# A change to a kernel

A Trainium2 kernel in raw Bass. Each change is traced through the code before it is run; then its result is given, and at the end why.

## The inputs

From the reference program:

~~~python
D_MODEL = 1024
BATCH = 1
SEQ = 256
DEPTH = 1
D_MIX = D_MODEL
HEAD_DIM = 64
NSA_HEADS = 8
NSA_KV_HEADS = 2
NSA_WIDTH = NSA_HEADS * HEAD_DIM
KV_W = NSA_KV_HEADS * HEAD_DIM
CONV_GROUPS = 8
CONV_WIDTH = D_MIX - NSA_WIDTH
CONV_K = 3
CMP_BLK = 32
CMP_STRIDE = 16
SEL_BLK = 64
SEL_TOPN = 8
WINDOW = 512
Q_BLK = 64
FORCE_SCORE = 1e4
REL_BUCKETS = 32
REL_MAX_DIST = 128
PEER_HEADS = 8
PEER_NKEYS = 128
PEER_EXPERTS = PEER_NKEYS * PEER_NKEYS
PEER_QDIM = 128
PEER_TOPK = 16
PEER_CHUNK = 128
EPS = 1e-6
IN_SIZES = (NSA_WIDTH, KV_W, KV_W, KV_W, KV_W, KV_W, KV_W, NSA_HEADS * 3,
            CONV_WIDTH, CONV_WIDTH, CONV_WIDTH)
IN_COLS = sum(IN_SIZES)
SPLIT_POINTS = tuple(int(v) for v in np.cumsum(IN_SIZES)[:-1])
ATT_HEADS = 8
ATT_HEAD_DIM = 128
ATT_WIDTH = ATT_HEADS * ATT_HEAD_DIM
MOBA_BLOCK = 256
MOBA_TOPK = 3
Q_CHUNK = 128
ROPE_THETA = 500000.0
ROPE_DIM = ATT_HEAD_DIM // 4
GDN_HEADS = 8
GDN_KDIM = 128
GDN_VDIM = 128
GDN_KWIDTH = GDN_HEADS * GDN_KDIM
def setup_inputs(seed=0):
    out = dict(first_inputs(seed))
    for name, value in second_inputs(seed + 1).items():
        if name != "x":
            out[name + "_2"] = value
    return out
def setup_inputs(seed=0):
    import zlib
    import numpy as np
    out = dict(_drawn_inputs(seed))
    spreads = {}
    factors = {'ln_ffn_g': 2.837, 'cmp_pe_k': 8.0, 'norm_attn_g': 3.153, 'norm_conv_g': 3.226}
    for name, (base, spread) in spreads.items():
        noise = np.random.default_rng([zlib.crc32(name.encode()), seed]).standard_normal(out[name].shape)
        drawn = base * np.exp(spread * noise) if base else spread * noise
        out[name] = __import__('jax').numpy.asarray(drawn.astype(out[name].dtype))
    for name, factor in factors.items():
        out[name] = (out[name] * factor).astype(out[name].dtype)
    return out
~~~

## The kernel

This version passes the check below. Parts that the changes do not touch are left out, as marked.

~~~python
import itertools
import math
from contextlib import ExitStack
import numpy as np
import concourse.bass as bass
from concourse import mybir
F32 = mybir.dt.float32
U32 = mybir.dt.uint32
ALU = mybir.AluOpType
ACT = mybir.ActivationFunctionType
AX = mybir.AxisListType.X
MUL, ADD, SUB, MAX, MIN = ALU.mult, ALU.add, ALU.subtract, ALU.max, ALU.min
P, D, S = 128, 1024, 256
EPS = 1e-6
NEG = -1e30
LOW = -3.0e38
NSLOT = 4
# ... lines 18 to 23 left out
K_ID, K_ONE, K_UT, K_LV, K_NEG = 0, 128, 256, 384, 384 + 7 * 128
# ... lines 25 to 29 left out
K_FLIP = K_EPS + 1
K_END = K_FLIP + P
V_C, V_BMOD, V_LNM, V_LNF, V_NA, V_NC, V_CW = 0, 8, 56, 64, 72, 76, 80
# ... lines 33 to 39 stand in the diff
    "pe_route": ("qp_mm", "qf_mm", "h2_mm", "keys_mm", "kf_mm", "spread_mm"),
    "pe_proj": ("proj", "bd_mm"),
    "pe_turn": ("rope_mm", "craw_mm", "oaT_mm", "obT_mm", "mT_mm"),
    "pe_moba": ("ms_mm", "mt_mm", "mo_mm"),
# ... lines 44 to 50 stand in the diff
    "ve_attn": ("B", "s_add", "s_max", "wgt"),
    "ve_mix": ("z", "conv", "amix", "cmix", "x1_gate", "x1"),
    "ve_route": ("route", "at8", "gsub", "expert", "idx", "gsum", "gwp", "fold"),
# ... lines 54 to 88 left out
class Book:
    def __init__(self, make):
        self.make, self.sems, self.at, self.by = make, {}, {}, {}
# ... lines 92 to 95 left out
class Line:
    def __init__(self, book, eng, name, counting):
        self.book, self.eng, self.name, self.counting = book, eng, name, counting
        self.count, self.place, self.passed, self.seen = {}, 0, {}, {}
    def sig(self, name, *at):
        stage = STAGE.get(name, name)
        n = self.count[stage] = self.count.get(stage, 0) + 1
        self.place += 1
        sem = self.book.sem(stage)
        assert self.book.by.setdefault(stage, self.name) == self.name
        assert not self.counting or (name, *at) not in self.book.at
        self.book.at[(name, *at)] = sem, n, self.name, self.place
        return sem, 1
    def dma(self, name, *event):
        n = self.count[name] = self.count.get(name, 0) + 16
        sem = self.book.sem(name)
        self.book.at[event] = sem, n, None, 0
        return sem, 16
    def wait_ge(self, *events):
        for e in events:
            e = e if isinstance(e, tuple) else (e,)
            if e not in self.book.at and self.counting:
                continue
            sem, value, by, place = self.book.at[e]
            if self.passed.get(by, 0) >= place if by else self.seen.get(sem.name, 0) >= value:
                continue
            if by:
                self.passed[by] = place
# ... lines 124 to 130 stand in the diff
    + [("w_out", 0, 512), ("w_out", 512, 512), ("wq", 0, 512), ("wq", 512, 512)])
FRONT = len(SLABS)
CONV = (2, 0, 1)
ORDER = ([(key, n) for n in range(2) for key in "qk"] + [("v", 0), ("v", 1)] + [((j, 0), 0) for j in CONV] + [("za", 0), ("za", 1)]
# ... lines 135 to 138 left out
         + [(key, n) for k2 in (("ga", "ba"), ("gb", "bb")) for n in range(2) for key in k2] + [("o", 0), ("o", 1)])
COLUMN = {"q": 0, "k": 1024, "v": 2048, "za": 3072, "zb": 7168, "ga": 8208, "gb": 9232, "ba": 0, "bb": 0, "o": 0,
          **{(j, g): 4096 + 1024 * j for j in range(3) for g in range(2)}}
SLABS += [({"ba": "wba", "bb": "wbb", "o": "wo2"}.get(key, "w_in2"), COLUMN[key] + 512 * n, 512) for a in range(2) for key, n in ORDER[a]]
# ... lines 143 to 150 stand in the diff
PE_TIME = {"proj": 1.75, "beta": 1.4, "products": 2.6, "inv_t": 1.8, "norm_h": 1.8}
VE_TIME = {"x2_norm": 1.3, "x2_out": 1.3, "norm_h": 1.2, "decay": 3.5, "ms": 1.5, "conv_lo": 2.1, "conv_hi": 2.8, "conv_silu": 1.4,
           "l2_root": 1.6, "l2_spread": 1.4, "za_out": 1.4, "bb_out": 1.4, "dec": 2.1, "products": 2.9, "inv_start": 2.1, "inv_t": 1.7,
# ... lines 154 to 169 left out
        if key in ("q", "k"):
            return "qk_out", key, n
        if key in ("ga", "gb"):
            return "gate_out", key, n
        if key in ("v", "za", "zb", "ba", "bb"):
# ... lines 175 to 245 left out
    for key, n in (("ba", 0), ("ga", 1), ("ba", 1), ("gb", 0)):
# ... lines 247 to 256 left out
def loop_chores():
# ... lines 258 to 266 left out
        for _ in range(n):
# ... lines 268 to 332 left out
        for _ in range(3):
# ... lines 334 to 442 left out
    last = second_last()
    do("accumulate", *lag)
    norm, last = last[:10], last[10:]
# ... lines 446 to 450 left out
def build(nc, x, cst, oh, pc, cmpw, keysT, rel, rows, ab, w_mod, w_in, w_out, wq, puv,
          w_in2, wba, wbb, wo2, out, scr):
    ctx = ExitStack()
    with ctx:
        def sb(name, shape, dt=F32):
# ... lines 456 to 460 left out
        weights = {"w_mod": w_mod, "w_in": w_in, "w_out": w_out, "wq": wq, "w_in2": w_in2, "wba": wba, "wbb": wbb, "wo2": wo2}
        K = sb("K", [P, K_END])
        PV = sb("PV", [P, V_END])
        X = sb("X", [P, 2, D])
        hT = sb("hT", [P, 8, S])
        tok2 = sb("tok2", [P, 2, D])
# ... lines 467 to 469 left out
        W = sb("W", [P, NSLOT, 8, 512])
        AR = sb("AR", [P, NGB * D])
        st = sb("st", [P, 64])
        modc = sb("modc", [P, 40])
        mixT = sb("mixT", [P, 8, S])
        PT = sb("PT", [P, 2, 1024])
        junk = sb("junk", [P, D])
        RT = sb("RT", [P, 6 * 256])
# ... lines 478 to 494 left out
        ones = K[:, K_ONE:K_ONE + P]
# ... lines 496 to 499 left out
        def ar(at, n):
            return AR[:, at:at + n]
# ... lines 502 to 505 left out
        cw = ar(0, 2240)
        blk = ar(4288, 960).rearrange("p (v u g n) -> p v u g n", v=2, u=16, g=2)
# ... lines 508 to 515 left out
        qT = ar(10240, 4 * S).rearrange("p (j t) -> p j t", j=4)
        ksT = ar(11264, S)
        kwT = ar(11520, S)
        vtok = ar(11776, 512).rearrange("p (a r d) -> p a r d", a=2, r=2)
# ... lines 520 to 525 left out
        sh1, sc1, sh2, sc2, g2c = (modc[:, 8 * n:8 * n + 8] for n in range(5))
# ... lines 527 to 532 left out
        def half_buf(n):
            return hT[:, 2 * n:2 * n + 2, :].rearrange("p k t -> p (k t)")
        def Pb(u):
            a = UNITS[u][0]
            nk = 128 * (a + 1)
            src = ((tok2[:, 0, :], tok2[:, 1, :]) if u < 4 else (R_POST, R_LNF))[u % 2]
# ... lines 539 to 611 left out
        def earlier(j, n):
            at = 3 * n + CONV.index(j) - 1
            return (CONV[at % 3], at // 3) if at >= 0 else None
        def four(n):
            return slice(4 * n, 4 * n + 4)
        def cells(l):
            return (slice(0, 64), slice(64, 128)) if l < 6 else (slice(0, 128),)
        def mask(l):
            return K[:, K_LV + l * 128:K_LV + l * 128 + 128].unsqueeze(1).to_broadcast([P, 4, P])
        def h(k):
            return ("h_v" if k // 2 % 2 == 0 else "h_a", k)
        def hx(a, k):
# ... lines 624 to 631 stand in the diff
            freed = [[] for _ in range(8)]
            held = set()
            def take(use, *events):
                while rotation[0] % 8 in held:
                    rotation[0] += 1
                n = rotation[0] % 8
                rotation[0] += 1
                bank[use] = n
                old, freed[n] = freed[n], list(events)
                if not events:
                    held.add(n)
                return ps[n], old
            def drop(use, *events):
                freed[bank[use]] = list(events)
# ... lines 646 to 662 stand in the diff
            def bias_row():
# ... lines 664 to 689 stand in the diff
                        for n, a in enumerate(tiles):
                            c = kk * 256 + n * P
# ... lines 692 to 717 stand in the diff
                    pe.wait_ge(*old, "skew", "K")
                    mm(b[:, :], K[:, K_FLIP:K_FLIP + P], mixT[:, 2 * q:2 * q + 2, :].rearrange("p h j -> p (h j)"),
                       start=True, stop=True).then_inc(*pe.sig("flip", q))
            def window():
                b, old = take("kw", ("kwT",))
                pe.wait_ge(*old)
                feat(b, 0, S_KW, 0, hT, h_k).then_inc(*pe.sig("kw_mm"))
                b, old = take("vw", ("gts",))
                pe.wait_ge(*old)
                for a in range(2):
                    t = token(b, a * 256, S_KW, P, 152, hT, a, h_k)
                t.then_inc(*pe.sig("vw_mm"))
            def conv_project(n, j2):
# ... lines 731 to 734 left out
                t.then_inc(*pe.sig("cv_mm", n, j2))
            def compress(v):
                b, old = take(("cmp", v), ("gel", v))
                pe.wait_ge(*old, ("blk", v, 1), "cw")
                for u in range(16):
                    at = 64 + v * 1024 + u * 64
# ... lines 741 to 754 left out
            def cmp_s1(a):
                n = 7 if a == 0 else 15
                bs = [take(("cs", a, g)) for g in range(2)]
                for hd in range(8):
                    g, j = hd // 4, hd % 4
                    pe.wait_ge(*bs[g][1], ("qT", 1), "kcT")
# ... lines 761 to 784 left out
            def scores_mm(u):
# ... lines 786 to 788 left out
                for j0 in range(0, 4, per):
                    b, old = take(("sc", u, j0))
                    pe.wait_ge(*old, ("qT", 1), ("kwT" if r else "ksT",))
# ... lines 792 to 805 left out
            def pv(u):
                a, g, r = UNITS[u]
                for kt in range(a + 1):
                    pe.wait_ge(("PTt", u, kt), "vs", "vw")
# ... lines 810 to 812 left out
            def ones_sum(use, src, wait, done):
# ... lines 814 to 817 left out
                t.then_inc(*pe.sig("ones_mm", *use))
# ... lines 819 to 824 left out
            def gate1_rows():
                for n in range(2):
                    b, old = take(("g1", n), ("g1", n))
                    pe.wait_ge(*old, ("mods", 4 + n), "K")
                    mm(b[:, :], ones, sums[4 + n], start=True, stop=True).then_inc(*pe.sig("g1_mm", n))
# ... lines 830 to 841 left out
            def mod_cols(use, ms, n, freed):
# ... lines 843 to 949 left out
            def proj(a, key, n, k0, k1):
                use, i = ("proj", a, key, n), slab_of(a, key, n)
# ... lines 952 to 955 left out
                for k in range(k0, k1):
# ... lines 957 to 964 left out
                    src = {"ba": oaT, "bb": obT, "o": mT}.get(key, hb_T)[a]
# ... lines 966 to 988 left out
            def decay_sum(a):
                b, old = take(("G", a), ("G", a))
                pe.wait_ge(*old, ("decay", a))
                mm(b[:, 0:8], UT, gl[:, a, :], start=True, stop=True).then_inc(*pe.sig("G_mm", a))
# ... lines 993 to 1024 left out
            def l2_spread(a, n):
                for j in range(2):
                    b, old = take(("l2s", a, j, n), (("l2_q", "l2_k")[j], a, n))
                    pe.wait_ge(*old, ("l2_dg", a, j, n))
                    mm(b[:, :], ones, dgl[a][:, j, :], start=True, stop=True).then_inc(*pe.sig("l2_sp", a, j, n))
# ... lines 1030 to 1057 left out
            def product(use, l, lhsT, rhs, free, ready):
                b, old = take(use, free)
                pe.wait_ge(*old, *ready)
# ... lines 1061 to 1063 left out
                t.then_inc(*pe.sig("inv_mm", *use))
# ... lines 1065 to 1089 left out
            def read_out(a, g):
                b, old = take(("ob", a, g))
                pe.wait_ge(*old, ("vn", a, g), ("Q", a, g, 1), *([("qd", g), ("S1", g)] if a else []))
                for q in range(4):
                    if a:
                        mm(b[:, q * P:q * P + P], qk[a, g][:, q, 1, :], S1[:, 4 * g + q, :], start=True, stop=False)
                    t = mm(b[:, q * P:q * P + P], QT[a, g][:, q, :], vn[a, g][:, q, :], start=(a == 0), stop=True)
                t.then_inc(*pe.sig("ob_mm", a, g))
            def ob_turn(a, g):
                turned(("obT", a, g), [ob[a, g][:, q, :] for q in range(4)], [("on", a, g)],
                       ("obT", a, g)).then_inc(*pe.sig("obT_mm", a, g))
            def m_turn(a, n):
# ... lines 1102 to 1109 stand in the diff
            window()
            o_old = [take(("O", a))[1] for a in range(2)]
            conv_project(0, 0)
# ... lines 1113 to 1171 left out
        def vector(eng, ve):
            tt, ts, stt, ttr = eng.tensor_tensor, eng.tensor_scalar, eng.scalar_tensor_tensor, eng.tensor_tensor_reduce
            cp, red, rec = eng.tensor_copy, eng.tensor_reduce, eng.reciprocal
            vmax, vidx, vrep = eng.max, eng.max_index, eng.match_replace
            steps = [0]
            def of(*use):
                return ps[bank[use if len(use) > 1 else use[0]]]
            def link(ins):
# ... lines 1180 to 1189 stand in the diff
                ts(tok2[:, a, :], X[:, a, :], r, None, MUL).then_inc(*ve.sig("xb", a))
            def weighted_rows(i, o, c, *name):
                w = slab(i)
                ve.wait_ge(("w", i), "cs")
                t = link(ts(o, w[:, 0, c], cs[:, 0:1], None, MUL))
                for k in range(1, 8):
                    ve.wait_ge(t)
                    ins = stt(o, w[:, k, c], cs[:, k:k + 1], o, MUL, ADD)
                    if k < 7:
                        t = link(ins)
# ... lines 1200 to 1212 stand in the diff
                        src, dst = of(key, k2)[:, kk * 256:kk * 256 + n], hT[:, k, lo:lo + n]
                        if sh is None:
                            t = ts(dst, src, sc[:, k:k + 1], None, MUL)
                        else:
# ... lines 1217 to 1227 stand in the diff
                                   cw[r, at:at + 8].unsqueeze(2).to_broadcast([64, 8, 15]), ADD)
                    t.then_inc(*ve.sig("blk", v, o))
            def flip_bias():
                for q in range(4):
                    ve.wait_ge(("flip", q))
                    cp(B[:, 2 * q:2 * q + 2, :], of("flip", q)[:, :].rearrange("p (h j) -> p h j", h=2)).then_inc(*ve.sig("B", q))
# ... lines 1234 to 1262 left out
            def cmp_s2(a):
# ... lines 1264 to 1267 left out
                for g in range(2):
                    src = of("cs", a, g)[:, 0:64].rearrange("p (h n) -> p h n", h=4)[:, :, 0:n]
# ... lines 1270 to 1290 left out
            def gated(j2):
                ve.wait_ge(("cv_mm", 2, j2), ("ccT", j2))
                tt(z[:, 2 * j2:2 * j2 + 2, 2:S + 2], of("cv", 2, j2)[:, :].rearrange("p (j t) -> p j t", j=2),
                   ccT[:, 2 * j2:2 * j2 + 2, :], MUL).then_inc(*ve.sig("z", j2))
# ... lines 1295 to 1325 left out
            def gate1_rows():
                for n in range(2):
                    o = R_G1[:, n * 512:n * 512 + 512]
                    ve.wait_ge(("g1_mm", n), ("rows", 2))
                    tt(o, of("g1", n)[:, :], o, ADD).then_inc(*ve.sig("g1", n))
            def attn_add(a, n):
                c = slice(n * 512, n * 512 + 512)
                ve.wait_ge(("o_mm", a, n), ("g1", 1), ("aroot", a))
                tt(junk[:, c], of("o", a, n)[:, :], R_G1[:, c], MUL).then_inc(*ve.sig("x1_gate", a, n))
                ve.wait_ge(("x1_gate", a, n))
                tt(X[:, a, c], X[:, a, c], junk[:, c], ADD).then_inc(*ve.sig("x1", a, n))
            def q_norm1(a):
                ve.wait_ge(("x1", a, 1))
                ttr(junk[:, :], X[:, a, :], X[:, a, :], 1.0 / D, EPS, MUL, ADD, st[:, 12 + a:13 + a]).then_inc(*ve.sig("n2_sq", a))
            def mod2():
                ve.wait_ge(("mod_cols2", 0))
                tt(modc[:, 16:32], of("modc2")[:, 0:16], PV[:, V_BMOD + 24:V_BMOD + 40], ADD).then_inc(*ve.sig("mod2"))
                ve.wait_ge("mod2")
                stt(sc2, sc2, 1.0, PV[:, V_LNF:V_LNF + 8], ADD, MUL).then_inc(*ve.sig("mod2_sc"))
            def gate2():
                ve.wait_ge(("mod_cols2", 1))
                tt(g2c, of("modg")[:, 0:8], PV[:, V_BMOD + 40:V_BMOD + 48], ADD).then_inc(*ve.sig("g2c"))
# ... lines 1348 to 1364 left out
            def part(a, hd, c):
                use = ("kf", hd) if a == 0 and hd < 2 else ("ks", a, hd // 2)
# ... lines 1367 to 1634 left out
            def l2_spread(a, n):
                for j in range(2):
                    o = qk[a, n][:, :, 1 - j, :]
                    ve.wait_ge(("l2_sp", a, j, n))
                    stt(o, o, (0.5 * DK, 0.5)[j], heads(of("l2s", a, j, n)[:, :]), MUL, MUL).then_inc(*ve.sig(("l2_q", "l2_k")[j], a, n))
# ... lines 1640 to 1655 left out
            def bb_out(a, n):
                g, m = gs[a, "gb", n], mrg[a][:, n * 512:n * 512 + 512]
                ve.wait_ge(("proj", a, "bb", n), ("gs", a, "gb", n))
                stt(g, g, 1.0, of("proj", a, "bb", n)[:, :], ADD, MUL).then_inc(*ve.sig("mgb", a, "bb", n))
# ... lines 1660 to 1694 left out
            def masked(a, l, g):
                ve.wait_ge(("Q", a, g, 1), ("Tt", 0, a, g) if l == 1 else ("inv_mm", "X", l - 1, a, g))
# ... lines 1697 to 1706 left out
            def lessen(l, use, o):
                ve.wait_ge(("inv_mm", *use))
                src = of(*use)[:, :].rearrange("p (h i) -> p h i", h=4)
# ... lines 1710 to 1739 left out
            def finish(a):
                r = st[:, 18 + a:19 + a]
                ve.wait_ge(("end_sq", a, 1))
                tt(r, st[:, 22 + 2 * a:23 + 2 * a], st[:, 23 + 2 * a:24 + 2 * a], ADD).then_inc(*ve.sig("end_sum", a))
                o_gain(a, 1)
                ve.wait_ge(("end_root", a))
                t = link(rec(r, r))
                ve.wait_ge(t, ("end_mul", a, 1))
                for n in range(2):
# ... lines 1749 to 1771 stand in the diff
            mods(5)
            compress_k()
            compress_v()
            mods(6)
# ... lines 1776 to 1779 left out
            mods(7)
# ... lines 1781 to 1799 left out
            ts(gnh[:, :], PV[:, V_GN:V_GN + 1], 0.5, None, MUL).then_inc(*ve.sig("gnh"))
# ... lines 1801 to 1815 left out
        def scalar(eng, ac):
            act = eng.activation
            steps = [0]
            def of(*use):
                return ps[bank[use if len(use) > 1 else use[0]]]
# ... lines 1821 to 1824 left out
            def copy(dst, src, *name, **how):
                act(dst, src, ACT.Copy, **how).then_inc(*ac.sig(*name))
# ... lines 1827 to 1831 left out
            def mod_row(n):
                ac.wait_ge(("modr", n))
                copy(half_buf(n)[0:1, 0:256], of("modr", n)[0:1, 0:256], "mod_row", n)
            def evacuate(key, k2s, lo, n, sc, sh, ready, name):
                for k2 in k2s:
                    for kk in range(2):
                        k = 2 * k2 + kk
                        ac.wait_ge(("turn_h", key, k2), *ready)
                        src, dst = of(key, k2)[:, kk * 256:kk * 256 + n], hT[:, k, lo:lo + n]
                        if sh is None:
                            t = act(dst, src, ACT.Copy, scale=sc[:, k:k + 1])
                        else:
                            t = act(dst, src, ACT.Identity, scale=sc[:, k:k + 1], bias=sh[:, k:k + 1])
                        t.then_inc(*ac.sig(*name(k)))
            def queries(j2):
# ... lines 1847 to 1856 stand in the diff
                src = of("vw")[:, :].rearrange("p (a d) -> p a d", a=2)
                ac.wait_ge("vw_mm")
                copy(vtok[:, :, 1, :], src[:, :, 0:128], "vw")
                act(gts, src[:, :, 128:152], ACT.Sigmoid).then_inc(*ac.sig("gts"))
            def conv_project(n, j2):
                ac.wait_ge(("cv_mm", n, j2))
                copy((cbT, ccT)[n][:, 2 * j2:2 * j2 + 2, :], of("cv", n, j2)[:, :].rearrange("p (j t) -> p j t", j=2),
                     ("cbT", "ccT")[n], j2)
# ... lines 1865 to 1915 left out
            def weight(p, late):
                a, m = p // 64, p % 64
                hd = m // 8
                for g in range(2):
# ... lines 1920 to 1925 left out
                    ac.wait_ge(t, "fold", ("acc", p - 4, g) if p >= 4 else "mod2_sc", ("wgt", 7) if late else ("mod_cols2", 0))
# ... lines 1927 to 1931 left out
            def x2_square(a, n, k, src, wait):
                ac.wait_ge(wait, *squares[k], *([("acc", 127, 1)] if a else [("turn_h", ("hx", 1), 3), ("pv", 7)]))
                act(dump[a][:, 512 * k:512 * k + 512], src, ACT.Square,
                    accum_out=st[:, 28 + 4 * a + 2 * k + n:29 + 4 * a + 2 * k + n]).then_inc(*ac.sig("x2_sq", a, n, k))
# ... lines 1936 to 1944 left out
            def norm_h(a):
                for k2 in (1, 3):
                    for kk in range(2):
                        k = 2 * k2 + kk
                        ac.wait_ge(("turn_h", ("hb", a), k2))
                        act(hb_T[a][:, k, :], of(("hb", a), k2)[:, kk * 256:kk * 256 + P], ACT.Copy,
                            scale=PV[:, V_PRE + k:V_PRE + k + 1]).then_inc(*ac.sig(*hb(a, k)))
# ... lines 1952 to 1966 left out
            def decay(a):
                row = tiny[:, 1, 8 * a:8 * a + 8]
# ... lines 1969 to 1972 left out
                act(row, row, ACT.Exp, scale=-1.0).then_inc(*ac.sig("dt_exp", a))
# ... lines 1974 to 2037 left out
            def inv_x(a, l, g):
                src = bank4("X", l, a, g)
                ac.wait_ge(("inv_mm", "X", l, a, g), ("Q", a, g, 1))
                for c in cells(l):
                    t = act(XB[a, g][c, :, c], src[c, :, c], ACT.Copy)
                t.then_inc(*ac.sig("X", l, a, g))
# ... lines 2044 to 2061 left out
            def o_square(a, n):
                ac.wait_ge(("proj", a, "o", n), ("mT_mm", a, 1))
                act(mrg[a][:, n * 512:n * 512 + 512], of("proj", a, "o", n)[:, :], ACT.Square,
                    accum_out=st[:, 22 + 2 * a + n:23 + 2 * a + n]).then_inc(*ac.sig("end_sq", a, n))
                if (a, n) == (1, 0):
                    act(st[:, 47:48], eps, ACT.Sqrt)
            def finish(a):
                r = st[:, 18 + a:19 + a]
                ac.wait_ge(("end_sum", a))
                act(r, r, ACT.Sqrt, scale=1.0 / D, bias=eps).then_inc(*ac.sig("end_root", a))
            dma = eng.dma_start
            dma(PV[:, :], pc).then_inc(*ac.dma("in_pc", "pc"))
            dma(oh_sb, oh).then_inc(*ac.dma("in_oh", "oh"))
            dma(PT[0:32, 1, 0:8], rel).then_inc(*ac.dma("in_oh", "oh"))
            dma(K[:, :], cst).then_inc(*ac.dma("in_K", "K"))
            ac.wait_ge("bias_row")
            dma(scr[:, 0:383], fh).then_inc(*ac.dma("in_oh", "scr"))
            ac.wait_ge("pc")
# ... lines 2080 to 2088 stand in the diff
            window()
            conv_project(0, 0)
            scores_add(0)
# ... lines 2092 to 2125 left out
        def gpsimd(eng, gp):
            def fetch(p, g, n, free):
# ... lines 2128 to 2142 left out
                eng.indirect_dma_start(GB[:, n, :], None, puv, bass.IndirectOffsetOnAxis(ap=idx[:, a, c:c + 1], axis=0)
                                       ).then_inc(*gp.dma(f"g{n}", "gat", p, g))
            eng.memset(z[:, :, 0:2], 0.0).then_inc(*gp.sig("zz"))
            for chore, *what in loop:
                if chore == "fetch":
# ... lines 2148 to 2159 stand in the diff
            def load_keys(a, *free):
# ... lines 2161 to 2181 stand in the diff
            load(16, ("mods", 4))
            load(15, ("cv_mm", 0, 1))
            load(17, ("mods", 5))
            load(19, ("mods", 6))
            load(18, ("cv_mm", 1, 1))
            load(21, ("mods", 7))
            load(20, ("cv_mm", 2, 1))
            load_keys(0, ("cv_mm", 2, 1))
            for chore, *what in loop:
# ... lines 2191 to 2198 left out
                elif chore == "proj" and what[4] == 8:
                    a, key, n = what[:3]
                    if slab_of(a, key, n) + 3 < len(SLABS):
                        if (a, key) == (0, "bb"):
                            sp.wait_ge(("gat", P - 1, 0))
# ... lines 2204 to 2207 left out
                elif chore == "finish":
                    for n in range(2):
                        a, c = what[0], slice(n * 512, n * 512 + 512)
                        sp.wait_ge(("end_out", a, n))
                        dma(out[a * P:a * P + P, c], ow[a][:, c]).then_inc(*sp.dma("out", "out"))
            sp.wait_ge("out")
# ... lines 2214 to 2218 left out
        def _(eng):
            tensor(eng, Line(book, eng, "pe", False))
        @block.vector
        def _(eng):
            vector(eng, Line(book, eng, "dve", False))
        @block.scalar
        def _(eng):
            scalar(eng, Line(book, eng, "act", False))
        @block.gpsimd
        def _(eng):
            gpsimd(eng, Line(book, eng, "pool", False))
        @block.sync
        def _(eng):
# ... lines 2232 to 2259 left out
def kernel(**inputs):
# ... lines 2261 to 2264 left out
    def cols(v):
# ... lines 2266 to 2269 left out
    pc = np.concatenate(
# ... lines 2271 to 2279 left out
    cmpw = np.concatenate([even_odd(a["cmp_pe_k"][0]), even_odd(a["cmp_pe_v"][0]), taps(a["cmp_wk1"][0]), taps(a["cmp_wv1"][0]),
# ... lines 2281 to 2309 left out
~~~

## The check

Each version is built for the chip and then run in the instruction-level simulator with its race detector on. The run must end, and the outputs must be finite and agree with the reference within bounds. A version can fail by a data race, a semaphore race, a deadlock, NaN or inf, wrong values, a read of memory that it has not written, or a refusal by the build. The simulator fills memory that was never written with NaN and refuses most reads of bytes that still belong to an earlier tile.

## Change 1, to the kernel above

~~~diff
--- before.py
+++ after.py
@@ -33,7 +33,7 @@
 V_PRE, V_CW2, V_GN, V_END = 92, 100, 196, 197
 STAGES = {
     "pe_cond": ("bias_mm", "modr", "mod_cols", "mod_cols2", "g1_mm", "g2_mm"),
-    "pe_qkv": ("q_mm", "c_mm", "ks_mm", "vs_mm", "kw_mm", "vw_mm", "flip"),
+    "pe_qkv": ("q_mm", "c_mm", "ksv_mm", "kw_mm", "vw_mm", "flip"),
     "pe_cmp": ("cmp_mm", "kc_mm", "vc_mm", "cs_mm", "pct_mm", "cmp_o"),
     "pe_attn": ("sc_mm", "tp_mm", "pv"),
     "pe_mix": ("ones_mm", "o_mm"),
@@ -44,7 +44,7 @@
     "pe_delta": ("l2_mm", "l2_sp", "G_mm", "dec_mm", "kd_mm", "kq_mm", "vB_mm"),
     "pe_inv": ("Tm_mm", "inv_mm"),
     "pe_vals": ("vn_mm", "S1_mm", "rest_mm", "ob_mm"),
-    "ve_cond": ("neg", "bias_row", "mod_sum", "mods", "mod1", "mod1_sc", "mod2", "mod2_sc", "g2c", "g1"),
+    "ve_cond": ("neg", "zero", "bias_row", "mod_sum", "mods", "mod1", "mod1_sc", "mod2", "mod2_sc", "g2c", "g1"),
     "ve_norm": ("x_sq", "xb", "n2_sq", "xn2"),
     "ve_h": ("h_v", "hx_v", "hb_v"),
     "ve_cmp": ("blk", "kcT", "vc", "cs_add", "cmp_sub", "cmp_p"),
@@ -124,7 +124,7 @@
             self.seen[sem.name] = value
             self.eng.wait_ge(sem, value)
 SLABS = (
-    [("w_mod", n * 512, 512) for n in range(4)]
+    [("w_mod", n * 512, 512) for n in (0, 2, 1, 3)]
     + [("w_in", 0, 512), ("w_mod", 3072, 512), ("w_mod", 3584, 512), ("w_in", 512, 512), ("w_mod", 4096, 512),
        ("w_in", 1024, 280), ("w_mod", 4608, 512), ("w_in", 1304, 512), ("w_mod", 2048, 512), ("w_mod", 2560, 512),
        ("w_in", 1816, 512), ("w_mod", 5120, 512), ("w_in", 2328, 512), ("w_mod", 5632, 512)]
@@ -143,8 +143,9 @@
 RING = (2, 0, 1)
 def slab_of(a, key, n):
     return FRONT + a * len(ORDER[a]) + ORDER[a].index((key, n))
+SLOT = (0, 1, 2, 3, None, 1, 2, 0, 1, None, 0, 3, 0, 1, 2, 3, 0, 1, 2, 3, 0, 1)
 def slot_of(i):
-    return i % NSLOT if i < FRONT else RING[(i - FRONT) % 3]
+    return SLOT[i] if i < FRONT else RING[(i - FRONT) % 3]
 S_Q, S_KV, S_KW, S_CV, S_WO, S_WQ = 4, 7, 9, (11, 14, 16), (18, 19), (20, 21)
 S_MOD = (5, 6, 8, 10, 12, 13, 15, 17)
 UNITS = [(a, g, r) for a in range(2) for g in range(2) for r in range(2)]
@@ -624,8 +625,12 @@
             return ("hx_v" if k // 2 % 2 == 0 and a == 0 else "hx_a", a, k)
         def hb(a, k):
             return ("hb_v" if k // 2 % 2 == 0 else "hb_a", a, k)
+        own = {S_Q: ar(12288, 4096).rearrange("p (k n) -> p k n", k=8), S_KW: ar(5952, 2240).rearrange("p (k n) -> p k n", k=8)}
+        MOD_AT = (0, 2, 1, 3)
         def slab(i):
-            return W[:, slot_of(i)]
+            return own[i] if i in own else W[:, slot_of(i)]
+        def quarters(v, part):
+            return v.rearrange("p (s h j) -> p s h j", s=2, h=2)[:, :, part, :]
         def tensor(eng, pe):
             mm, tr = eng.matmul, eng.transpose
             rotation = [0]
@@ -646,17 +651,17 @@
                 held.discard(bank[use])
             def of(use):
                 return ps[bank[use]]
-            def feat(b, o, i, c, src, ready):
-                pe.wait_ge(("w", i))
-                for k in range(8):
+            def feat(b, o, i, c, src, ready, k0=0, k1=8, whole=True, last=True):
+                pe.wait_ge(("w", i) if k1 == 8 else ("wl", i))
+                for k in range(k0, k1):
                     pe.wait_ge(*ready(k))
-                    t = mm(b[:, o:o + S], slab(i)[:, k, c:c + P], src[:, k, :], start=(k == 0), stop=(k == 7))
+                    t = mm(b[:, o:o + S], slab(i)[:, k, c:c + P], src[:, k, :], start=(k == 0 and whole), stop=(k == 7 and last))
                 return t
-            def token(b, o, i, c, n, src, a, ready):
-                pe.wait_ge(("w", i))
-                for k in range(8):
+            def token(b, o, i, c, n, src, a, ready, k0=0, k1=8, whole=True, last=True):
+                pe.wait_ge(("w", i) if k1 == 8 else ("wl", i))
+                for k in range(k0, k1):
                     pe.wait_ge(*ready(k))
-                    t = mm(b[:, o:o + n], src[:, k, a * P:a * P + P], slab(i)[:, k, c:c + n], start=(k == 0), stop=(k == 7))
+                    t = mm(b[:, o:o + n], src[:, k, a * P:a * P + P], slab(i)[:, k, c:c + n], start=(k == 0 and whole), stop=(k == 7 and last))
                 return t
             def h_k(k):
                 return [h(k)]
@@ -664,26 +669,34 @@
                 b, _ = take("bias", ("bias_row",))
                 pe.wait_ge("oh", "neg")
                 mm(b[0:8, 0:383], tab, oh_sb, start=True, stop=True).then_inc(*pe.sig("bias_mm"))
-            def mod_front():
-                cols, _ = take("modc", ("mod1",))
-                def columns(n):
-                    for j in range(4):
-                        c = slice(j * P, j * P + P)
-                        pe.wait_ge("K", ("mod_row", n) if j < 2 else ("mod_sum", n))
-                        lhsT, one = (half_buf(n)[0:1, c], ones[0:1, 0:1]) if j < 2 else (half_buf(n)[:, c], ones[:, 0:1])
-                        t = mm(cols[:, 4 * n + j:4 * n + j + 1], lhsT, one, start=True, stop=True)
-                    return t
-                for n in range(4):
+            def mod_columns(n):
+                cols, at = of("modc"), 4 * MOD_AT[n]
+                for j in range(4):
+                    c = slice(j * P, j * P + P)
+                    row = n < 2 and j < 2
+                    pe.wait_ge("K", ("mod_row", n) if row else ("mod_sum", n))
+                    lhsT, one = (half_buf(n)[0:1, c], ones[0:1, 0:1]) if row else (half_buf(n)[:, c], ones[:, 0:1])
+                    t = mm(cols[:, at + j:at + j + 1], lhsT, one, start=True, stop=True)
+                return t
+            def mod_first():
+                take("modc")
+                open_banks()
+                for n in range(2):
                     r, old = take(("modr", n), ("mod_row", n))
                     pe.wait_ge(*old, ("w", n), "cs")
                     for k in range(8):
                         t = mm(r[0:1, 0:256], cs[:, k:k + 1], slab(n)[:, k, 0:256], start=(k == 0), stop=(k == 7))
                     t.then_inc(*pe.sig("modr", n))
-                    if n:
-                        columns(n - 1)
-                columns(3).then_inc(*pe.sig("mod_cols"))
-            def norm_T(key, tiles, at, ready, frees):
-                for k2 in range(4):
+                mod_columns(0)
+                mod_columns(1).then_inc(*pe.sig("mod_cols", 0))
+            def mod_second():
+                mod_columns(2)
+                mod_columns(3).then_inc(*pe.sig("mod_cols", 1))
+                drop("modc", ("mod1", 1))
+            def x_at(a, k):
+                return tok2[:, a, k * P:k * P + P]
+            def norm_T(key, tiles, at, ready, frees, k2s=range(4)):
+                for k2 in k2s:
                     b, old = take((key, k2), frees(2 * k2 + 1))
                     pe.wait_ge(*old, "K")
                     for kk in range(2):
@@ -692,26 +705,37 @@
                             pe.wait_ge(ready(a))
                             t = tr(b[:, c:c + P], at(a, 2 * k2 + kk), ident)
                     t.then_inc(*pe.sig("turn_h", key, k2))
+            def open_banks():
+                for use in (("q", 0), ("q", 1), "c", "ksv"):
+                    b, old = take(use)
+                    pe.wait_ge(*old, "K", "zero")
+                    mm(b[:, :], ones[0:1, :], RT[0:1, 0:512], start=True, stop=False)
+            def queries_lo():
+                for j2 in range(2):
+                    for jj in range(2):
+                        feat(of(("q", j2)), jj * 256, S_Q, (2 * j2 + jj) * P, hT, h_k, k1=4, whole=False)
             def queries():
                 for j2 in range(2):
-                    b, old = take(("q", j2), ("qT", j2))
-                    pe.wait_ge(*old)
                     for jj in range(2):
-                        t = feat(b, jj * 256, S_Q, (2 * j2 + jj) * P, hT, h_k)
+                        t = feat(of(("q", j2)), jj * 256, S_Q, (2 * j2 + jj) * P, hT, h_k, k0=4, whole=False, last=(jj == 1))
                     t.then_inc(*pe.sig("q_mm", j2))
+                    drop(("q", j2), ("qT", j2))
+            def keys_values_lo():
+                for v in range(2):
+                    feat(of("c"), v * S, S_KV, v * P, hT, h_k, k1=4, whole=False)
+                feat(of("ksv"), 0, S_KV, 256, hT, h_k, k1=4, whole=False)
+                for a in range(2):
+                    token(of("ksv"), 256 + a * P, S_KV, 384, P, hT, a, h_k, k1=4, whole=False)
             def keys_values():
                 for v in range(2):
-                    b, old = take(("c", v), ("blk", v, 1))
-                    pe.wait_ge(*old)
-                    feat(b, 0, S_KV, v * P, hT, h_k).then_inc(*pe.sig("c_mm", v))
-                b, old = take("ks", ("ksT",))
-                pe.wait_ge(*old)
-                feat(b, 0, S_KV, 256, hT, h_k).then_inc(*pe.sig("ks_mm"))
-                b, old = take("vs", ("vs",))
-                pe.wait_ge(*old)
+                    t = feat(of("c"), v * S, S_KV, v * P, hT, h_k, k0=4, whole=False, last=(v == 1))
+                t.then_inc(*pe.sig("c_mm"))
+                drop("c", ("blk", 0, 1), ("blk", 1, 1))
+                feat(of("ksv"), 0, S_KV, 256, hT, h_k, k0=4, whole=False, last=False)
                 for a in range(2):
-                    t = token(b, 256 + a * P, S_KV, 384, P, hT, a, h_k)
-                t.then_inc(*pe.sig("vs_mm"))
+                    t = token(of("ksv"), 256 + a * P, S_KV, 384, P, hT, a, h_k, k0=4, whole=False, last=(a == 1))
+                t.then_inc(*pe.sig("ksv_mm"))
+                drop("ksv", ("ksT",), ("vs",))
             def flip_bias():
                 for q in range(4):
                     b, old = take(("flip", q), ("B", q))
@@ -1102,8 +1126,12 @@
                 turned(("mT", a, n), [mrg[a][:, (4 * n + q) * P:(4 * n + q) * P + P] for q in range(4)], [("mgo", a, n)],
                        ("mT", a, n)).then_inc(*pe.sig("mT_mm", a, n))
             bias_row()
-            mod_front()
-            norm_T("h", (0, 1), lambda a, k: tok2[:, a, k * P:k * P + P], lambda a: ("xb", a), h)
+            mod_first()
+            norm_T("h", (0, 1), x_at, lambda a: ("xb", a), h, k2s=range(3))
+            queries_lo()
+            norm_T("h", (0, 1), x_at, lambda a: ("xb", a), h, k2s=(3,))
+            keys_values_lo()
+            mod_second()
             queries()
             keys_values()
             flip_bias()
@@ -1180,10 +1208,11 @@
                 steps[0] += 1
                 ins.then_inc(*ve.sig("dve", steps[0]))
                 return ("dve", steps[0])
+            def x_squares(a):
+                ve.wait_ge("x")
+                ttr(tok2[:, a, :], X[:, a, :], X[:, a, :], 1.0 / D, EPS, MUL, ADD, st[:, 8 + a:9 + a]).then_inc(*ve.sig("x_sq", a))
             def norm_x(a):
                 r = st[:, 8 + a:9 + a]
-                ve.wait_ge("x")
-                ttr(junk[:, 0:D], X[:, a, :], X[:, a, :], 1.0 / D, EPS, MUL, ADD, r).then_inc(*ve.sig("x_sq", a))
                 ve.wait_ge(("x_root", a))
                 t = link(rec(r, r))
                 ve.wait_ge(t)
@@ -1200,13 +1229,15 @@
                 ins.then_inc(*ve.sig(*name))
             def mods(m):
                 weighted_rows(S_MOD[m], sums[m], slice(0, 512), "mods", m)
-            def mod1():
-                ve.wait_ge("mod_cols", "pc")
-                tt(modc[:, 0:16], of("modc")[:, 0:16], PV[:, V_BMOD:V_BMOD + 16], ADD).then_inc(*ve.sig("mod1"))
-                ve.wait_ge("mod1")
-                stt(sc1, sc1, 1.0, PV[:, V_LNM:V_LNM + 8], ADD, MUL).then_inc(*ve.sig("mod1_sc"))
-            def evacuate(key, lo, n, sc, sh, ready, name):
-                for k2 in (0, 2):
+            def mod1(part):
+                f = slice(4 * part, 4 * part + 4)
+                ve.wait_ge(("mod_cols", part), "pc")
+                tt(quarters(modc[:, 0:16], part), quarters(of("modc")[:, 0:16], part), quarters(PV[:, V_BMOD:V_BMOD + 16], part),
+                   ADD).then_inc(*ve.sig("mod1", part))
+                ve.wait_ge(("mod1", part))
+                stt(sc1[:, f], sc1[:, f], 1.0, PV[:, V_LNM + 4 * part:V_LNM + 4 * part + 4], ADD, MUL).then_inc(*ve.sig("mod1_sc", part))
+            def evacuate(key, lo, n, sc, sh, ready, name, k2s=(0, 2)):
+                for k2 in k2s:
                     for kk in range(2):
                         k = 2 * k2 + kk
                         ve.wait_ge(("turn_h", key, k2), *ready)
@@ -1217,11 +1248,11 @@
                             t = ts(dst, src, sc[:, k:k + 1], sh[:, k:k + 1], MUL, ADD)
                         t.then_inc(*ve.sig(*name(k)))
             def blocks(v):
-                ve.wait_ge(("c_mm", v), "cw")
+                ve.wait_ge("c_mm", "cw")
                 for o in range(2):
                     for g in range(2):
                         r = slice(64 * g, 64 * g + 64)
-                        src = of("c", v)[r, 0:256].rearrange("p (n u o) -> p o u n", u=8, o=2)[:, o]
+                        src = of("c")[r, v * S:v * S + S].rearrange("p (n u o) -> p o u n", u=8, o=2)[:, o]
                         for e in range(2):
                             at = 32 * v + 16 * o + 8 * e
                             t = tt(blk[64 * o:64 * o + 64, v, 8 * e:8 * e + 8, g, :], src[:, :, e:e + 15],
@@ -1749,23 +1780,30 @@
                     c = slice(n * 512, n * 512 + 512)
                     stt(ow[a][:, c], ow[a][:, c], r, X[:, a, c], MUL, ADD).then_inc(*ve.sig("end_out", a, n))
             eng.memset(PT[32:33, 1, 0:8], NEG).then_inc(*ve.sig("neg"))
+            eng.memset(RT[0:1, 0:512], 0.0).then_inc(*ve.sig("zero"))
             ve.wait_ge("bias_mm")
             cp(fh, of("bias")[0:8, 0:383]).then_inc(*ve.sig("bias_row"))
             for a in range(2):
+                x_squares(a)
+            for a in range(2):
                 norm_x(a)
-            for n in range(4):
+            for n in range(2):
                 weighted_rows(n, half_buf(n)[:, 256:512], slice(256, 512), "mod_sum", n)
-            mod1()
-            evacuate("h", 0, S, sc1, sh1, ["mod1_sc"], h)
+            mod1(0)
+            evacuate("h", 0, S, sc1, sh1, [("mod1_sc", 0)], h, k2s=(0,))
+            for n in range(2, 4):
+                weighted_rows(n, half_buf(n), slice(0, 512), "mod_sum", n)
+            mod1(1)
+            evacuate("h", 0, S, sc1, sh1, [("mod1_sc", 1)], h, k2s=(2,))
             mods(0)
-            mods(1)
             blocks(0)
             blocks(1)
             flip_bias()
+            mods(1)
             mods(2)
-            mods(3)
             scores_add(0)
             weigh(0)
+            mods(3)
             scores_add(1)
             weigh(1)
             mods(4)
@@ -1847,10 +1885,9 @@
                 ac.wait_ge(("q_mm", j2))
                 copy(qT[:, 2 * j2:2 * j2 + 2, :], of("q", j2)[:, :].rearrange("p (j t) -> p j t", j=2), "qT", j2, scale=0.125)
             def keys_values():
-                ac.wait_ge("ks_mm")
-                copy(ksT, of("ks")[:, 0:256], "ksT")
-                ac.wait_ge("vs_mm")
-                copy(vtok[:, :, 0, :], of("vs")[:, 256:512].rearrange("p (a d) -> p a d", a=2), "vs")
+                ac.wait_ge("ksv_mm")
+                copy(ksT, of("ksv")[:, 0:256], "ksT")
+                copy(vtok[:, :, 0, :], of("ksv")[:, 256:512].rearrange("p (a d) -> p a d", a=2), "vs")
             def window():
                 ac.wait_ge("kw_mm")
                 copy(kwT, of("kw")[:, 0:256], "kwT")
@@ -2080,9 +2117,10 @@
             act(cs, PV[:, V_C:V_C + 8], ACT.Silu).then_inc(*ac.sig("cs"))
             for a in range(2):
                 x_root(a)
-            for n in range(4):
+            for n in range(2):
                 mod_row(n)
-            evacuate("h", (1, 3), 0, S, sc1, sh1, ["mod1_sc"], h)
+            for part in range(2):
+                evacuate("h", (1 + 2 * part,), 0, S, sc1, sh1, [("mod1_sc", part)], h)
             for j2 in range(2):
                 queries(j2)
             keys_values()
@@ -2148,12 +2186,14 @@
                     fetch(*what)
         def sync(eng, sp):
             dma = eng.dma_start
+            def load_part(i, k, *signal):
+                src, a, n = SLABS[i]
+                dma(slab(i)[:, k:k + 4, 0:n], weights[src][:, 8 * a + k * n:8 * a + (k + 4) * n].rearrange("p (k n) -> p k n", k=4)
+                    ).then_inc(*sp.dma(*signal))
             def load(i, *free):
-                src, a, n = SLABS[i]
                 sp.wait_ge(*free)
                 for k in (0, 4):
-                    dma(slab(i)[:, k:k + 4, 0:n], weights[src][:, 8 * a + k * n:8 * a + (k + 4) * n].rearrange("p (k n) -> p k n", k=4)
-                        ).then_inc(*sp.dma(f"w{slot_of(i)}", "w", i))
+                    load_part(i, k, f"w{i}" if slot_of(i) is None else f"w{slot_of(i)}", "w", i)
             def load_row(r, name, *free):
                 sp.wait_ge(*free)
                 dma(rowb[:, r, :], rows[r, :].partition_broadcast(P)).then_inc(*sp.dma(f"row{r}", *name))
@@ -2161,21 +2201,28 @@
                 sp.wait_ge(*free)
                 dma(kT_sb[a], keys3).then_inc(*sp.dma("in_keys", "keys", a))
             dma(X[:, :, :], x.rearrange("(a p) d -> p a d", p=P)).then_inc(*sp.dma("in_x", "x"))
-            for i in range(NSLOT):
-                load(i)
-            for i in range(NSLOT):
-                load(4 + i, ("modr", i), ("mod_sum", i))
+            load(0)
+            load(1)
+            load_part(S_Q, 0, "wq_lo", "wl", S_Q)
+            load(2)
+            load(3)
+            sp.wait_ge(("modr", 0), ("mod_sum", 0))
+            load_part(S_KV, 0, "wk_lo", "wl", S_KV)
+            load_part(S_Q, 4, "wq_hi", "w", S_Q)
+            load_part(S_KV, 4, "w0", "w", S_KV)
+            load(5, ("modr", 1), ("mod_sum", 1))
+            dma(cw[:, :], cmpw).then_inc(*sp.dma("in_cw", "cw"))
             sp.wait_ge("scr")
             dma(mixT[:, :, :], bass.AP(tensor=scr.tensor, offset=0, ap=[[1, P], [384, 8], [1, 256]])
                 ).then_inc(*sp.dma("in_skew", "skew"))
-            dma(cw[:, :], cmpw).then_inc(*sp.dma("in_cw", "cw"))
-            load(9, ("mods", 0))
-            load(10, ("mods", 1))
-            load(8, ("q_mm", 1))
-            load(11, "vs_mm")
-            load(13, "vw_mm")
-            load(12, ("mods", 2))
-            load(14, ("mods", 3))
+            load(S_KW)
+            load(11, ("mod_sum", 3))
+            load(6, ("mod_sum", 2))
+            load(8, ("mods", 0))
+            load(10, "ksv_mm")
+            load(14, ("mods", 1))
+            load(13, ("mods", 2))
+            load(12, ("mods", 3))
             load_row(2, ("rows", 2))
             dma(bdw[:, :, :], w_in2[:, 8 * 8192:8 * 8208].rearrange("p (k n) -> p k n", k=8)).then_inc(*sp.dma("in_bdw", "bdw"))
             dma(abb[:, :], ab[0, :].partition_broadcast(P)).then_inc(*sp.dma("in_ab", "abb"))
~~~

### Trace

1. Hunks in order.
 - STAGES: "ks_mm" and "vs_mm" become "ksv_mm"; "zero" joins "ve_cond".
 - SLABS: the first four w_mod slabs load in column order 0, 1024, 512, 1536. A SLOT table replaces `i % NSLOT` for the 22 front slabs; slabs 4 and 9 get None.
 - `own`: slab 4 at AR 12288..16384, slab 9 at AR 5952..8192. `quarters` and MOD_AT are new.
 - PE: `feat` and `token` split over k; `mod_first`/`mod_second`; `open_banks` zeroes four banks; q, c and ksv accumulate in two passes; k and v share banks.
 - DVE: `x_squares` dumps into tok2; `mod1(part)`; split `evacuate`; memset of RT; mods(1) and mods(3) move later.
 - ACT: two mod rows instead of four; evacuation by part; one ksv wait.
 - SP: `load_part`, new load order, new semaphores wq_lo, wk_lo, wq_hi, w9.

2. Slot table against frees. SLOT has 22 entries and FRONT is 22.
 - Slot 0 holds 0, 7, 10, 12, 16, 20. Slab 7 follows `sp.wait_ge(("modr", 0), ("mod_sum", 0))`, both readers of slab 0. `load(10, "ksv_mm")` follows the last reader of slab 7; 12 follows mods 3 (S_MOD[3]=10); 16 follows mods 4 (12); 20 follows cv 2 (16).
 - Slot 1 holds 1, 5, 8, 13, 17, 21, freed by modr/mod_sum 1, mods 0, mods 2, mods 5, mods 7.
 - Slot 2 holds 2, 6, 14, 18, freed by mod_sum 2, mods 1, cv 1.
 - Slot 3 holds 3, 11, 15, 19, freed by mod_sum 3, cv 0, mods 6.
 Is dropping modr 2 and 3 from the frees safe? `mod_first` runs `for n in range(2)`, so PE no longer reads slabs 2 and 3. Each old occupant has its reader waited for.

3. DMA counts. w0: load(0) gives 32, then `load_part(S_KV, 4, "w0", "w", S_KV)` gives 48, so ("w",7) means w0 >= 48. Can another DMA fill that? load(0) has landed before modr 0, and load(10) is issued only after ksv_mm, so only the intended 16 can. The low halves have their own semaphores, and PE waits `("wl", i)` before k 0..3. The high pass waits ("w",4)=wq_hi 16. One semaphore per in-flight piece is what the Trainium skill's DMA page asks for.

4. Modulation columns. Slab 1 holds w_mod columns 1024..1535, i.e. scale entries 0..3; `at = 4 * MOD_AT[1]` = 8. Slab 2 goes to 4, slab 3 to 12. `quarters` with part 0 picks 0..3 and 8..11, part 1 picks 4..7 and 12..15. The sets agree with what each mod_cols signal covers.
 For n<2, columns j<2 read half_buf row 0 from `mod_row`, and j>=2 read 256..511 from `mod_sum`. For n>=2, `weighted_rows(n, half_buf(n), slice(0, 512), ...)` writes all 512 first. No unwritten operand appears here.

5. half_buf aliases hT: half 0 is k 0,1; half 1 is k 2,3; half 2 is k 4,5; half 3 is k 6,7. Does evacuation overwrite sums still being read? k 0..3 are written after ("mod1_sc",0), which follows ("mod_cols",0) on the final matmul of columns 1; matmuls complete in order. k 4..7 follow ("mod1_sc",1) and thus ("mod_cols",1). Both halves are ordered on DVE and ACT.

6. PSUM bank modc is read by DVE in mod1(0) and written later by `mod_second`. Could they collide? mod_columns(2) waits ("mod_sum",2), which DVE issues after mod1(0), where `ve.wait_ge(("mod1", part))` has already waited for the PSUM read. The start flags there clear bits, not data, and nothing accumulates in that bank. Ordered.

7. Bank rotation. bias 0; modc 1; q0 2; q1 3; c 4; ksv 5; modr0 6; modr1 7. Turn k2=0 takes 0 (waits bias_row), k2=1 skips the held banks to 6 (mod_row 0), k2=2 takes 7 (mod_row 1), k2=3 takes 0 after h_v 1. Flips then take 1 to 4, freed by mod1 1, qT 0, qT 1 and both blk events; kw takes 5 after ksT and vs; vw takes 6; O takes 7 and 0. Every reader is in its bank's free list.

8. Accumulation. `mm(b[:, :], ones[0:1, :], RT[0:1, 0:512], start=True, stop=False)` writes zero to all 512 columns and sets their bits on 128 partitions. Later matmuls into those banks have start=False, since `whole=False` makes `start=(k == 0 and whole)` false. Two regions sharing a bank therefore never clear each other. Per region: one zero, k 0..3, then k 4..7. For q, jj=0 ends without stop and jj=1 stops; the skill's PSUM page says last_mm has no observable effect. ksv columns 0..255, 256..383 and 384..511 are all covered; c uses v*S on both write and read. Window keeps the defaults and one-pass starts.

9. Is RT written before PE reads it? `eng.memset(RT[0:1, 0:512], 0.0)` signals "zero", and open_banks waits "K", "zero". Other early tenants of RT are in left-out lines; nothing printed writes it before then.

10. tok2 as dump: `ttr(tok2[:, a, :], ...)` precedes `ts(tok2[:, a, :], X..., r, ...)`. norm_x waits ("x_root", a), which needs the square's sum; x_root's own line is left out, but it consumes st column 8+a as before. Transposes wait xb, so they read the scaled rows.

11. AR aliasing. Slab 9 ends at 8192, clear of qT at 10240; slab 4 begins at 12288, where vtok ends (11776+512). blk ends at 5248 and cw at 2240. Later tenants of 12288 upward, and any before 5952..8192, are defined in left-out lines, as is NGB; this cannot be settled. The cw load moves ahead of the scr wait; where fh lies is also unprinted.

12. Waiting cycles. PE's queries_lo needs h 0..3, hence mod_cols 0, issued already, and turns 0 and 1, also issued. Turn 3 needs h_v 1. mod_second needs mod_sum 2 and 3, which DVE reaches after evacuating k2=0, needing only turn 0. ACT's part 1 needs turn 3 and mod1_sc 1. SP: load(10) needs ksv_mm, fed only by earlier loads; load(6) and load(8) precede it, so mods(1) and mods(2) are fed. flip_bias waits flips, whose skew DMA precedes them on SP; flip 3 needs blocks, earlier on DVE. mods(3) now follows weigh(0), and load(12) follows mods(3); the mods(4) that needs it comes later on DVE, and load(14) waits only for mods 1. Whether an unprinted PE step before scores 0 waits for mods 3 cannot be seen.

13. Names: c_mm, ksv_mm, mod1 and mod_cols have matching new waiters in every printed place. Operands are legal: K=1 matmul in fp32, 512 columns, one bank; memset on SBUF.

14. Weighing: no printed line shows a fault. The riskiest access is the accumulation across interrupted passes in shared banks, closed by the open_banks matmul and `start=(k == 0 and whole)`. The residual risk is hidden aliasing in AR or RT, which would be a race if the two uses are not ordered. The forecast is a pass.

Verdict before the run: it passes the check (chance of passing: 75 in 100).

### Result

The version passed the check.

## Why change 1 passed

A near version failed with a data race:

~~~text
RaceCondition: Single-core race (core 0)
WRITE(junk) without proper synchronization with prior op WRITE(junk) which is DVE instruction #3, but this WRITE is only synchronized with DVE instructions through #1.
Prior Instruction I-3297 : DVE TENSOR_TENSOR_REDUCE wait:S[s_in_x]>=16 out=[dt.float32@junk_set:[[1024, 128], [1, 1024]], dt.float32@st_set+8:[[64, 128], [1, 1]]] in=[dt.float32@X_set:[[2048, 128], [1, 1024]], dt.float32@X_set:[[2048, 128], [1, 1024]], 0.000001, 0.0009765625] isa_opcode=174 verify=True op_name=TENSOR_TENSOR_REDUCE rd1_en=True subdim=0 shape=CustomDveShape.TTSS imm2=0.0 row=1 perf_max=0 stateful=False 
[cut]
~~~

From that version to this one (the hunks that bear on the fault; 7 others are left out):

~~~diff
--- before.py
+++ after.py
@@ -1208,5 +1211,5 @@
             def x_squares(a):
                 ve.wait_ge("x")
-                ttr(junk[:, 0:D], X[:, a, :], X[:, a, :], 1.0 / D, EPS, MUL, ADD, st[:, 8 + a:9 + a]).then_inc(*ve.sig("x_sq", a))
+                ttr(tok2[:, a, :], X[:, a, :], X[:, a, :], 1.0 / D, EPS, MUL, ADD, st[:, 8 + a:9 + a]).then_inc(*ve.sig("x_sq", a))
             def norm_x(a):
                 r = st[:, 8 + a:9 + a]
~~~

The easiest place to break is `x_squares`, now run for a=0 and a=1 back to back on the Vector engine. Before the change `norm_x(a)` held the square itself. Between the two squares it waited `("x_root", a)`, a ScalarE result that presumably follows the square's sum (its line is not printed), so both could share `junk[:, 0:D]`. Taking the squares out removes that wait.

The near version kept `junk`. Its message names I-3297, the first reduction, DVE instruction #3, and a second write of `junk` synchronized only through #1. The second write's own line is cut from the message; the square for a=1 fits it. The near version's start-up lines are not printed: the number 3 fits one memset (#1) and the `cp` to `fh` (#2), while this version has two memsets before the `cp`. That #1 fits `ve.wait_ge("bias_mm")`, whose matmul waited for "neg".

In this version the full-width output is `tok2[:, a, :]`, one disjoint row block per a, and the sums go to separate `st` columns, so the pair has no shared bytes. The later `ts(tok2[:, a, :], ...)` is ordered behind its own square by `ve.wait_ge(("x_root", a))`.

The deciding rule comes from the message: two writes of the same bytes on the Vector engine need a wait or an explicit drain between them, and queue order does not count. The Trainium skill's Vector page says a same-engine read-after-write needs a semaphore. It measures no write-after-write, so harm on a chip is not shown here.

The trace in hindsight. The forecast was right. Step 10 comes nearest: it orders the square before `ts(tok2...)`. It never notes that the two squares lost the wait between them, nor that separate `tok2` rows replace it, which is the near version's fault. Step 14 names the shared-bank accumulation as riskiest, which the printed message does not bear on. The slot table, the count of 48 and the bank rotation recount correctly. Steps 9 and 11 rest on left-out lines for RT and AR, and step 10 on the unprinted `x_root`; the pass settles these doubts for the simulator only. Step 12's open question about a PE step before scores 0 is settled by the run having ended.

To carry over. When a change places two calls of a helper next to each other, check that a scratch output they shared was not kept safe by a wait that stood between them. Give each call its own bytes or a wait.
